# A change to a kernel

A Trainium2 kernel in Tile. Each change is traced through the code before it is run; then its result is given, and at the end why.

## The inputs

From the reference program:

~~~python
D_MODEL = 1024
BATCH = 1
SEQ = 512
DEPTH = 1
CTX_LEN = 256
GRID_W = 64
HY_WIDTH = 512
HY_BANDS = 16
HY_EMB = 2 * HY_BANDS + 1
HY_FILTER_ORDER = 64
HY_DECAY_TARGET = 1e-2
HY_DECAY_SHORT = 0.3
HY_DECAY_LONG = 1.5
RW_HEADS = 8
RW_HEAD = 64
RW_WIDTH = RW_HEADS * RW_HEAD
LORA_W = 64
LORA_A = 64
LORA_G = 128
RW_LN_EPS = 64e-5
SCAN_DIRECTIONS = (False, True)
HY_COLS = 3 * HY_WIDTH
RW_COLS = 3 * RW_WIDTH + LORA_W + LORA_A + LORA_G
GATE_COLS = 2 * D_MODEL
IN_COLS = HY_COLS + RW_COLS + GATE_COLS
RW_SPLITS = (RW_WIDTH, 2 * RW_WIDTH, 3 * RW_WIDTH, 3 * RW_WIDTH + LORA_W, 3 * RW_WIDTH + LORA_W + LORA_A)
STATE_LO = RW_WIDTH
STATE_HI = 3 * RW_WIDTH + LORA_W + LORA_A
N_EXPERTS = 16
D_EXPERT = 2048
EC_CAPACITY = 2
NORM_EPS = 1e-6
kernel_name = 'hyena_rwkv7_ec_moe_diffusion_block'
~~~

The reference program's inputs, by name, type and shape:

~~~text
x: float32 [1, 512, 1024]
c: float32 [1, 1024]
ctx: float32 [1, 256, 1024]
c_ctx: float32 [1024]
mod_w: float32 [1, 1024, 6144]
mod_b: float32 [1, 6144]
norm1_pre: float32 [1, 1024]
norm1_post: float32 [1, 1024]
norm2_pre: float32 [1, 1024]
norm2_post: float32 [1, 1024]
w_in: float32 [1, 1024, 5376]
hy_conv_w: float32 [1, 3, 1536]
hy_conv_b: float32 [1, 1536]
hy_ffn_w1: float32 [1, 33, 64]
hy_ffn_b1: float32 [1, 64]
hy_ffn_w2: float32 [1, 64, 64]
hy_ffn_b2: float32 [1, 64]
hy_ffn_w3: float32 [1, 64, 1024]
hy_freq: float32 [1, 64]
hy_bias: float32 [1, 512]
hy_proj: float32 [1, 512, 1024]
rw_mu: float32 [1, 2, 1792]
rw_w0: float32 [1, 2, 512]
rw_w_up: float32 [1, 2, 64, 512]
rw_a0: float32 [1, 2, 512]
rw_a_up: float32 [1, 2, 64, 512]
rw_g_up: float32 [1, 128, 512]
rw_k_k: float32 [1, 512]
rw_k_a: float32 [1, 512]
rw_r_k: float32 [1, 8, 64]
rw_ln_g: float32 [1, 512]
rw_ln_b: float32 [1, 512]
rw_proj: float32 [1, 512, 1024]
w_out: float32 [1, 1024, 1024]
router_w: float32 [1, 1024, 16]
exp_w1: float32 [1, 16, 1024, 2048]
exp_w3: float32 [1, 16, 1024, 2048]
exp_w2: float32 [1, 16, 2048, 1024]
~~~

## The kernel

This version passes the check below. Parts that the changes do not touch are left out, as marked.

~~~python
import math
from contextlib import ExitStack
import numpy as np
import concourse.bass as bass
import concourse.tile as tile
from concourse import mybir
F32 = mybir.dt.float32
F32R = mybir.dt.float32r
BF16 = mybir.dt.bfloat16
AF = mybir.ActivationFunctionType
ALU = mybir.AluOpType
AX = mybir.AxisListType
PSUM = bass.MemoryType.PSUM
P = 128
D = 1024
T = 512
CT = 256
S = T + CT
HYW = 512
HY = 1536
RW = 1792
NE = 16
CAP = 64
DF = 2048
KD = D // P
C = 64
NCH = S // C
NCC = CT // C
BASE = 16
NM0 = 4
NST = 1
MLAG = 1
NW0 = 16
NWM = (0, 8, 0, 0, 0, 0, 0, 0)
HB = (0, 1) * 4
PJO = ((1, 0), (0, 1))
HPB = 300
NPW = 256
NRAW = 2
NW3 = 2
NGT = 5
EWS = ((0,), (0,), (0,))
NMW, NW2, NWH = 2, 5, 3
FW = 72 + 64 + 2 * HYW
DECAY = -math.exp(-0.5) / 2.0
EPS = 1e-6
EPS_LN = 64e-5
NMS, NAR, NBK, NUV, NBT = (3, 2), 3, 1, 2, 2
WORDS = {"k3": 3 * T}
TWO = {"w1": 2, "ta": 2, "gs": 2}
ROWS = [("c", 8), ("c_ctx", 8), ("norm1_pre", 8), ("rw_mu", 28), ("rw_w0", 8), ("rw_a0", 8), ("rw_k_k", 4),
        ("rw_k_a", 4), ("rw_r_k", 4), ("rw_ln_g", 4), ("rw_ln_b", 4), ("hy_bias", 4), ("norm2_pre", 8),
        ("hy_conv_w", 36), ("hy_conv_b", 12), ("mod_b", 48)]
ROWSPLIT = 12
def row_places():
    at, place, t = 0, {}, 0
    for n, (name, k) in enumerate(ROWS):
        if n == ROWSPLIT:
            t, at = 1, 0
        place[name] = (t, at, k)
        at += k
    return place
PLACE = row_places()
def tables():
# ... lines 65 to 75 left out
    def off(b, rows, cols):
        return (rows // (2 * b) == cols // (2 * b)) & (rows // b % 2 == 0) & (cols // b % 2 == 1)
# ... lines 78 to 89 left out
    kc["cmask"] = cm
    at, where, parts = 0, {}, []
    for n, a in kc.items():
        where[n] = (at, a.shape[1])
        at += a.shape[1]
        parts.append(a)
    kcon = np.concatenate(parts, 1).astype(f)
    tt = np.concatenate([np.arange(0, T, 2), np.arange(1, T, 2)])
    ff = np.concatenate([np.arange(T // 2), np.arange(T - 1, T // 2 - 1, -1)])
# ... lines 99 to 115 left out
WHERE, TABLES = tables()
# ... lines 117 to 139 left out
class Plan:
    def __init__(self, nc):
        self.on, self.ops, self.open, self.nc = False, [], None, nc
        self.last = {}
    def engine(self, name):
        real, plan = getattr(self.nc, name), self
        class Proxy:
            def __getattr__(self, what):
                f = getattr(real, what)
                if not plan.on:
                    return f
                return lambda *a, **k: plan.add(name, what, f, a, k)
        return Proxy()
    def cut(self):
        self.open = None
    @staticmethod
    def region(ap):
        lo, hi = 0, 0
        for s, n in list(ap.ap)[1:]:
            lo, hi = lo + min(0, s * (n - 1)), hi + max(0, s * (n - 1))
        if str(ap.space).endswith(bass.MemoryType.DRAM):
            return ap.tensor.name, 0, 1, 0, 1 << 40, True
        w, n = ap.ap[0]
        p, f = ap.offset // w, ap.offset % w
        return ap.tensor.name, p, p + n, f + lo, f + hi + 1, False
# ... lines 165 to 207 left out
        self.ops.append(dict(e=engine, calls=[call], cost=cost, lat=lat, reads=reads, writes=writes))
        return None
    def run(self, tc):
# ... lines 211 to 218 left out
            def after(j, full):
                if j != i:
                    o["pred"][j] = o["pred"].get(j, False) or full
# ... lines 222 to 252 left out
        while any(ready.values()):
# ... lines 254 to 264 left out
            o["at"] = s
            order.append(o)
            for j in o["succ"]:
                p = ops[j]
                p["from"] = max(p["from"], s + o["cost"] + (0.0 if p["e"] == o["e"] == "tensor" else o["lat"]))
                left[j] -= 1
                if not left[j]:
                    ready.setdefault(p["e"], []).append(p)
        self.span = max(free.values())
        with tc.manual_schedule():
# ... lines 275 to 278 left out
def program(nc, tc, I, out, dbg=None):
    ctx = ExitStack()
    plan = Plan(nc)
    V, G, A, TE, SY = (plan.engine(e) for e in ("vector", "gpsimd", "scalar", "tensor", "sync"))
    cut = plan.cut
    def dump(name, ap):
        if dbg and name in dbg:
            SY.dma_start(out=dbg[name], in_=ap)
    def mm(*a, **k):
        return TE.matmul(*a, **k)
    def act(out, in_, func, bias=0.0, scale=1.0, accum=None):
        kw = {} if accum is None else {"accum_out": accum}
        if func == AF.Copy:
            return A.activation(out, in_, func, scale=scale, **kw)
        return A.activation(out, in_, func, bias=bias, scale=scale, **kw)
    def tt(e, out, a, b, op):
        e.tensor_tensor(out, a, b, op=op)
    def stt(out, a, s, b, op0, op1):
        V.scalar_tensor_tensor(out, a, s, b, op0=op0, op1=op1)
    def ts(e, out, a, s1, s2=None, op0=ALU.mult, op1=None):
        kw = {} if op1 is None else {"op1": op1}
        e.tensor_scalar(out, a, s1, s2, op0=op0, **kw)
    def parts(hi, lo, raw, e=V):
        act(hi, raw, AF.Copy)
        tt(e, lo, raw, hi, ALU.subtract)
    cp = ctx.enter_context(tc.tile_pool(name="const", bufs=1))
    raws = ctx.enter_context(tc.tile_pool(name="raw", bufs=NRAW))
    zl = cp.tile([P, P], BF16, name="zl")
    V.memset(zl, 0.0)
    def raw_tile(name):
        return raws.tile([P, 1024], F32, tag="raw", name=name)
    kcon = cp.tile([P, TABLES["k_con"].shape[1]], F32, name="kcon")
    def K(name, n=None):
        a, w = WHERE[name]
        return kcon[:, a:a + w]
    ident = K("ident")
    def transpose(out, in_, n=P):
        TE.transpose(out, in_, ident[0:n, 0:n])
    cols = cp.tile([P, 2, P], F32, name="cols")
    def col(name, i=0, n=1):
        t, a, k = PLACE[name]
        return cols[:, t, a + i:a + i + n]
    mcol = cp.tile([P, 4, KD, 2], F32, name="mcol")
    modA = cp.tile([P, 2, KD, 2], F32, name="modA")
    par = cp.tile([P, 64], F32, name="par")
    hinv = cp.tile([P, 4], F32, name="hinv")
    m_d = tc.dram_tile([2, D], F32, name="m_d")
    g_d = tc.dram_tile([16, P, T], F32, name="g_d")
    h_d = tc.dram_tile([2, P, KD, T // 2], F32, name="h_d")
    vt_d = tc.dram_tile([4, S, P], F32, name="vt_d")
    u_d = tc.dram_tile([4, P, T], F32, name="u_d")
    y_d = tc.dram_tile([4, P, T], F32, name="y_d")
    rings = {}
    def turns(key, make, n):
        r = rings.setdefault(key, [[], 0])
        if len(r[0]) < n:
            r[0].append(make(f"{key}_{len(r[0])}"))
        r[1] += 1
        return r[0][(r[1] - 1) % n]
    cz_d = tc.dram_tile([12, P, S], F32, name="cz_d")
    k3_d = tc.dram_tile([4, P, 3, S], F32, name="k3_d")
    w_in = I["w_in"]
    with ExitStack() as t1:
        ps = t1.enter_context(tc.tile_pool(name="ps", bufs=1, space=PSUM))
        def bank(tag, bufs, name):
            return ps.tile([P, 512], F32, tag=tag, bufs=bufs, name=name)
        def pmm(name):
            return bank("mm", 1, name)
        def pfl(name):
            return bank("fl", 1, name)
        def pump(n, bk, after):
            zw = zl.rearrange("p (a b) -> p a b", a=1).to_broadcast([P, NPW // P, P])
            with tc.issue_after(after.ins) if after else ExitStack():
                for _ in range(n):
                    mm(bk[:, 256:256 + NPW].rearrange("p (a b) -> p a b", b=P), zl, zw, start=True, stop=True)
        turn = [0]
        def pxx(name):
            turn[0] += 1
            return (pmm, pfl, lambda n: bank("sc", 2, n), lambda n: bank("st", 2, n), lambda n: bank("sc", 2, n),
                    lambda n: bank("st", 2, n))[turn[0] % 6](name)
        tw = t1.enter_context(ExitStack())
        tp = tw.enter_context(tc.tile_pool(name="t1", bufs=1))
        we = t1.enter_context(ExitStack())
        wp = we.enter_context(tc.tile_pool(name="wp", bufs=1, side="right"))
        def columns(o, name, hp):
            w = raw_tile(f"w_{name}").rearrange("p (k f) -> p k f", k=KD)
            SY.dma_start(out=w, in_=w_in[o // P])
            h = wp.tile([P, KD, P], F32R, tag="wh", bufs=NWH, name=f"wh_{name}")
            l = wp.tile([P, KD, P], F32R, tag="wl", bufs=NWH, name=f"wl_{name}")
            parts(h, l, w)
            return h, l
        filler = [raw_tile]
        def project(pt, w, src):
            n = src[0].shape[2]
            for k in range(KD):
                mm(pt[:, :n], w[0][:, k, :], src[0][:, k, :], start=k == 0, stop=False)
            for i, j in PJO:
                for k in range(KD):
                    last = mm(pt[:, :n], w[i][:, k, :], src[j][:, k, :], start=False, stop=(i, j) == PJO[1] and k == KD - 1)
            return last
        def taps(dst, pt, n, before, centre, after, bias=0.0):
            act(dst, pt[:, :n], AF.Identity, bias=bias, scale=centre)
            stt(dst[:, 1:n], pt[:, 0:n - 1], before, dst[:, 1:n], ALU.mult, ALU.add)
            stt(dst[:, 0:n - 1], pt[:, 1:n], after, dst[:, 0:n - 1], ALU.mult, ALU.add)
        def rw_col(pt, dst, w, m, src):
            last = project(pt, w, src)
            taps(dst, pt, src[0].shape[2], col("rw_mu", m), par[:, m:m + 1], col("rw_mu", 14 + m))
            return last
        early_w, stage = [], []
        sc = tp.tile([P, KD, 32], F32, name="sc")
        sg = tp.tile([P, T], F32, name="sg")
        lw = tp.tile([P, S], F32, name="lw")
        def mod_tiles(n):
            ws = []
            for kh in range(2):
                if early_w:
                    pool, tag = early_w[0]
                    size = 2048 if tag in ("hca", "hcb") else 4096
                    if not stage:
                        t_ = pool.tile([P, size], F32, tag=tag, name=f"mw{n}{kh}")
                        stage.extend(t_[:, 1024 * i:1024 * (i + 1)] for i in range(size // 1024))
                    w = stage.pop(0)
                    if not stage:
                        early_w.pop(0)
                else:
                    w = filler[0](f"mw{n}{kh}")
# ... lines 405 to 408 left out
        def mod_both(n, v, ws):
# ... lines 410 to 415 left out
            mp = ep.tile([P, 256], F32, tag="mp", bufs=2, name=f"mp{n}")
# ... lines 417 to 423 left out
        def mod_sum(n):
            ws = mod_tiles(n)
            for k in range(4):
                act(ws[k], ws[k], AF.Copy, scale=sc[:, k, 0:1])
                stt(ws[k], ws[k + 4], sc[:, k + 4, 0:1], ws[k], ALU.mult, ALU.add)
            for k in range(2):
                tt(G, ws[k], ws[k], ws[k + 2], ALU.add)
            acc = pc_.tile([P, 256], F32, tag="acc", bufs=MLAG + 1, name=f"acc{n}")
            tt(G, acc, ws[0], ws[1], ALU.add)
            return acc
        def mod_columns(n, v, acc):
            pc = bank("lv", 1, f"pc{n}")
            for i in range(2):
                mm(pc[:, i:i + 1], acc[:, i * P:(i + 1) * P], K("ones"), start=True, stop=True)
            o = (n % 4) * 2
            tt(V, mcol[:, v, o:o + 2, 0], pc[:, 0:2], col("mod_b", 2 * n, 2), ALU.add)
        def mod_row(n, i, acc):
            b = tp.tile([1, 256], F32, tag="mb", name=f"mb{n}")
            SY.dma_start(out=b, in_=I["mod_b"][0:1, n * 256:(n + 1) * 256])
            pc = bank("lv", 1, f"pc{n}")
            mm(pc[0:1, 0:256], K("ones"), acc, start=True, stop=True)
            tt(V, b, pc[0:1, 0:256], b, ALU.add)
            SY.dma_start(out=m_d[i:i + 1, (n % 4) * 256:(n % 4 + 1) * 256], in_=b)
        p1 = t1.enter_context(ExitStack())
        pc_ = p1.enter_context(tc.tile_pool(name="pc", bufs=1))
        with ExitStack() as e1:
            ep = e1.enter_context(tc.tile_pool(name="early", bufs=1))
            early_w += [(pc_, t_) for t_ in ("ha", "hb", "hca", "hcb", "Hs")]
            kt = ep.tile([P, T + HYW + 4], F32, name="kt")
            fw = ep.tile([64, FW], F32, name="fw")
            A.dma_start(out=cols, in_=I["cols"])
            A.dma_start(out=fw, in_=I["filt"])
            A.dma_start(out=kt[:33, 0:T], in_=I["k_t"][:33, 0:T])
            A.dma_start(out=kt[:, T:], in_=I["k_t"][:, T:])
            xt = ep.tile([P, 6, D], F32, name="xt")
            MORD = (0, 4, 1, 5, 2, 6, 3, 7)
            mw = {}
# ... lines 461 to 469 left out
            f1 = pc_.tile([P, 4, HYW], F32, tag="RR", name="f1")
            fs_ = pc_.tile([P, 4, HYW], F32, tag="II", name="fs_")
            th = ep.tile([P, 16], F32, name="th")
            cc = col("c", 0, 16)
            G.memset(sc, 0.0)
            act(th[:, 0:16], cc, AF.Tanh, scale=0.5)
            stt(th[:, 0:16], th[:, 0:16], 1.0, cc, ALU.add, ALU.mult)
            ts(V, sc[:, :, 0], th[:, 0:8], 0.5)
            ts(V, sc[:, :, 1], th[:, 8:16], 0.5)
            for n in range(4):
                act(fs_[:, n, :], kt[:, T:T + HYW], AF.Exp, scale=kt[:, T + HYW + n:T + HYW + n + 1])
            mu0, mu1 = col("rw_mu", 0, 14), col("rw_mu", 14, 14)
            tt(V, par[:, 0:14], mu0, mu1, ALU.add)
# ... lines 483 to 486 left out
            for slot, r in ((0, slice(64, 128)), (1, slice(0, 64))):
                ts(V, par[r, 30 + 8 * slot:34 + 8 * slot], ka[r], 0.5)
                ts(V, par[r, 34 + 8 * slot:38 + 8 * slot], ka[r], -0.5, 1.0, ALU.mult, ALU.add)
            rk = col("rw_r_k", 0, 4)
            tt(V, par[:, 46:50], ka, rk, ALU.mult)
            stt(par[:, 50:54], rk, 2.0, par[:, 46:50], ALU.mult, ALU.subtract)
            ts(V, par[:, 46:50], par[:, 46:50], 0.5)
            V.memset(par[:, 54:55], EPS)
            V.memset(par[:, 55:56], EPS_LN)
            hT = [pc_.tile([P, KD, T], F32R, tag=f"h{t_}", name=f"h{t_}") for t_ in "ab"]
            hTc = [pc_.tile([P, KD, CT], F32R, tag=f"hc{t_}", name=f"hc{t_}") for t_ in "ab"]
            ss = ep.tile([P, 8], F32, name="ss")
            junk = ep.tile([P, D], BF16, name="junk")
            for n in range(6):
                act(junk, xt[:, n, :], AF.Square, accum=ss[:, n:n + 1])
                if n not in (3, 5):
                    continue
                r = slice(0, 4) if n == 3 else slice(4, 6)
                act(ss[:, r], ss[:, r], AF.Sqrt, bias=par[:, 54:55], scale=1.0 / D)
                V.reciprocal(ss[:, r], ss[:, r])
                for m in range(r.start, r.stop):
# ... lines 508 to 513 left out
                    stt(modA[:, 0, f, z], mcol[:, 1, f, z], 1.0, col("norm1_pre", 2 * i, 2), ALU.add, ALU.mult)
            for k in range(KD):
                ph = bank("st", 2, f"ph{k}")
                for n in range(4):
                    transpose(ph[:, n * P:(n + 1) * P], xt[:, n, k * P:(k + 1) * P])
                act(hT[0][:, k, :], ph, AF.Identity, bias=mcol[:, 0, k, 0:1], scale=modA[:, 0, k, 0:1])
                hraw = ep.tile([P, T], F32, tag="hraw", bufs=3, name=f"hraw{k}")
                ts(V, hraw, ph, modA[:, 0, k, 0:1], mcol[:, 0, k, 0:1], ALU.mult, ALU.add)
                tt((V, G)[HB[k]], hT[1][:, k, :], hraw, hT[0][:, k, :], ALU.subtract)
                SY.dma_start(out=h_d[:, :, k].rearrange("h p t -> p h t"), in_=hraw.rearrange("p (h t) -> p h t", h=2))
            for k in range(KD):
                pc = bank("st", 2, f"phc{k}")
                for n in range(2):
                    transpose(pc[:, n * P:(n + 1) * P], xt[:, 4 + n, k * P:(k + 1) * P])
                hc = ep.tile([P, CT], F32, tag="hc", bufs=2, name=f"hc{k}")
                ts(V, hc, pc[:, :CT], modA[:, 0, k, 1:2], mcol[:, 0, k, 1:2], ALU.mult, ALU.add)
                parts(hTc[0][:, k, :], hTc[1][:, k, :], hc, G)
            if dbg and "hT" in dbg:
                for k in range(KD):
                    dd = ep.tile([P, T], F32, tag="fv", name=f"dd{k}")
                    tt(V, dd, hT[0][:, k, :], hT[1][:, k, :], ALU.add)
                    SY.dma_start(out=dbg["hT"][:, k, :], in_=dd)
            hid = kt[:33, 0:T]
            wgt = fw[:33, 0:64]
            MAGIC = 1.5 * 2.0 ** 23
# ... lines 539 to 541 left out
            for lay in range(2):
                pf = pmm(f"pf{lay}")
                mm(pf[:64, :], wgt, hid, start=True, stop=True)
                v = ep.tile([64, T], F32, tag="ab", bufs=2, name=f"fv{lay}")
                kk_ = ep.tile([64, T], F32, tag="f0", bufs=2, name=f"fk{lay}")
# ... lines 547 to 552 left out
                hid = ep.tile([64, T], F32, tag="fh", bufs=2, name=f"fh{lay}")
                act(hid, v, AF.Sin)
                wgt = fw[:, 72:136]
            asum = pc_.tile([P, HYW], F32, tag="asum", name="asum")
            for n in range(4):
                f0 = ep.tile([P, HYW], F32, tag="f0", bufs=2, name=f"f0{n}")
                for half, f in ((0, f0), (1, f1[:, n, :])):
                    pf = bank("sc", 2, f"pw{n}{half}")
                    mm(pf, hid[:, n * P:(n + 1) * P], fw[:, 136 + half * HYW:136 + (half + 1) * HYW], start=True, stop=True)
                    tt(V, f, pf, fs_[:, n, :], ALU.mult)
                    if n == 0 and half == 1:
                        V.memset(f1[0:1, 0, :], 0.0)
                    if n == 0 and half == 0:
                        act(asum, f, AF.Abs)
                    else:
                        ab = ep.tile([P, HYW], F32, tag="ab", bufs=2, name=f"ab{n}{half}")
                        act(ab, f, AF.Abs)
                        tt(G, asum, asum, ab, ALU.add)
                tt(V, fs_[:, n, :], f0, f1[:, n, :], ALU.add)
                tt(V, f1[:, n, :], f0, f1[:, n, :], ALU.subtract)
        with ExitStack() as e3:
            hp = e3.enter_context(tc.tile_pool(name="hy", bufs=1))
            u = hp.tile([P, 8, T], F32, name="u")
            filler[0] = lambda name: hp.tile([P, 1024], F32, tag="mw", bufs=NMW, name=name)
            todo, summed = list(range(8, 24)), []
            def mods():
                if todo:
                    n = todo.pop(0)
                    summed.append((n, mod_sum(n)))
            def mods_end(after):
                if len(summed) > MLAG or summed and not todo:
                    n, acc = summed.pop(0)
                    with tc.issue_after(after.ins):
                        if 12 <= n < 20:
                            mod_columns(n, n // 4 - 1, acc)
                        else:
                            mod_row(n, int(n >= 20), acc)
            Hs = pc_.tile([P, 8, HYW], F32, tag="Hs", name="Hs")
            left = [(i, q) for q in range(2) for i in range(2)]
            def spectrum():
                if left:
                    i, q = left.pop(0)
                    kh = hp.tile([P, 4, P], F32, tag="t_", bufs=1, name=f"kh{i}{q}")
# ... lines 596 to 607 left out
            eo = [hp.tile([P, 2, HYW], F32, tag=f"eo{q}", name=f"eo{q}") for q in range(2)]
            for g in range(4):
                for q in (1, 2, 0):
# ... lines 611 to 625 left out
                    zt = u[:, 4 + g, :] if q == 2 else u[:, g, :] if q == 0 else hp.tile([P, T], F32, tag="zt", bufs=2, name=f"zt{n}")
# ... lines 627 to 633 left out
                for q, fold in ((0, ALU.add), (1, ALU.subtract)):
                    f = hp.tile([P, T // 2], F32, tag="fold", bufs=1, name=f"fold{g}{q}")
# ... lines 636 to 648 left out
            def rwkv_column(m):
                w = columns(HY + P * m, f"c{m}", hp)
                mods()
                cz = hp.tile([P, S], F32, tag="cz", bufs=2, name=f"cz{m}")
# ... lines 653 to 656 left out
                if m >= 4:
                    if m >= 8:
                        SY.dma_start(out=cz_d[m], in_=cz)
                        vt = hp.tile([P, 6, P], F32, tag="vt", name=f"vt{m}")
                        for a, b in ((0, 4), (4, 6)):
                            pv = pxx(f"pv{m}{a}")
                            for i in range(a, b):
                                transpose(pv[:, (i - a) * P:(i - a + 1) * P], cz[:, i * P:(i + 1) * P])
                            act(vt[:, a:b].rearrange("p n c -> p (n c)"), pv[:, 0:(b - a) * P], AF.Copy)
                        SY.dma_start(out=vt_d[m - 8].rearrange("(n p) c -> p n c", p=P), in_=vt)
                    else:
                        g = m - 4
                        kk = hp.tile([P, S], F32, tag="kk", name=f"kk{g}")
                        nv = hp.tile([P, S], F32, tag="nv", name=f"nv{g}")
                        act(kk, cz, AF.Square, scale=col("rw_k_k", g))
                        for a, b in ((0, CT), (CT, S)):
                            pn = pxx(f"pn{g}{a}")
                            mm(pn[:, :b - a], K("bones"), kk[:, a:b], start=True, stop=True)
                            ts(V, nv[:, a:b], pn[:, :b - a], 1e-24, None, ALU.max)
                        act(nv, nv, AF.Sqrt)
                        V.reciprocal(nv, nv)
                        stt(kk, cz, col("rw_k_k", g), nv, ALU.mult, ALU.mult)
                        SY.dma_start(out=k3_d[g][:, 0], in_=kk)
                        for n, (x0, x1) in ((1, (kk, cz)), (2, (cz, kk))):
                            SY.dma_start(out=k3_d[g][0:64, n], in_=x0[0:64])
                            SY.dma_start(out=k3_d[g][64:128, n], in_=x1[64:128])
                else:
                    SY.dma_start(out=cz_d[m][:, CT:], in_=cz[:, CT:])
            for m in (4, 8, 5, 9, 6, 10, 7, 11, 0):
                rwkv_column(m)
            kf = pc_.tile([P, 2, 2 * T], F32, tag="hca", name="kf")
            SY.dma_start(out=kf, in_=I["k_f"].rearrange("(n p) f -> p n f", p=P))
            ki = pc_.tile([P, 4, T], F32, tag="hcb", name="ki")
            SY.dma_start(out=ki, in_=I["k_i"].rearrange("(n p) f -> p n f", p=P))
            if dbg and "H" in dbg:
                SY.dma_start(out=dbg["H"].rearrange("q p f -> p q f"), in_=Hs)
            RR = pc_.tile([P, 4, HYW], F32, tag="RR", name="RR")
            II = pc_.tile([P, 4, HYW], F32, tag="II", name="II")
            for f in range(4):
                if f < 3:
                    rwkv_column(1 + f)
                pe, po = pxx(f"pE{f}"), pxx(f"pO{f}")
                for pt, q in ((pe, 0), (po, 1)):
                    for n in range(2):
                        mm(pt, kf[:, n, q * T + f * P:q * T + (f + 1) * P], eo[q][:, n, :], start=n == 0, stop=n == 1)
                t_ = hp.tile([P, 2, HYW], F32, tag="t_", name=f"t_{f}")
                tt(V, RR[:, f, :], pe, Hs[:, f, :], ALU.mult)
                tt(V, t_[:, 0, :], po, Hs[:, 4 + f, :], ALU.mult)
                tt(V if f == 3 else G, RR[:, f, :], RR[:, f, :], t_[:, 0, :], ALU.add)
                tt(V, II[:, f, :], po, Hs[:, f, :], ALU.mult)
                tt(V, t_[:, 1, :], pe, Hs[:, 4 + f, :], ALU.mult)
                tt(V if f == 3 else G, II[:, f, :], II[:, f, :], t_[:, 1, :], ALU.subtract)
            for g in range(4):
                pt = pxx(f"pye{g}")
                for f in range(4):
                    mm(pt[:, 0:256], RR[:, f, g * P:(g + 1) * P], ki[:, f, 0:256], start=f == 0, stop=f == 3)
                po = pxx(f"pyo{g}")
                for f in range(4):
                    mm(po[:, 0:256], II[:, f, g * P:(g + 1) * P], ki[:, f, 256:512], start=f == 0, stop=f == 3)
                yo = hp.tile([P, 256], F32, tag="fold", bufs=1, name=f"yo{g}")
                act(yo, po[:, 0:256], AF.Copy)
                yy = hp.tile([P, T], F32, tag="zt", bufs=2, name=f"yy{g}")
                tt(V, yy[:, 256:512], pt[:, 0:256], yo, ALU.add)
                tt(V, yy[:, 255::-1], pt[:, 0:256], yo, ALU.subtract)
                z = u[:, 4 + g, :]
                act(z, z, AF.Copy, scale=col("hy_bias", g))
                stt(yy, yy, hinv[:, g:g + 1], z, ALU.mult, ALU.add)
                tt(V, yy, yy, u[:, g, :], ALU.mult)
                SY.dma_start(out=u_d[g], in_=yy)
                if dbg and "yhy" in dbg:
                    SY.dma_start(out=dbg["yhy"][:, g, :], in_=yy)
        p1.close()
        we.close()
        with ExitStack() as e2:
            rp = e2.enter_context(tc.tile_pool(name="rw", bufs=1, reuse_waits="tile"))
            fwd_seq = list(range(NCH))
            bwd_seq = list(range(NCC - 1, -1, -1)) + list(range(NCH - 1, NCC - 1, -1))
            seqs = (fwd_seq, bwd_seq)
            HR = (slice(0, 64), slice(64, 128))
            def buf(key, shape, n=1):
                size = math.prod(shape[1:])
                t = turns(key, lambda name: rp.tile([P, WORDS.get(key, size)], F32, name=name), TWO.get(key, n))[:, 0:size]
                if len(shape) == 2:
                    return t
                d = "abcdef"[:len(shape) - 1]
                return t.rearrange(f"p ({' '.join(d)}) -> p {' '.join(d)}", **dict(zip(d[1:], shape[2:])))
            free = {"sc": ["sc", "sc", "mm"], "st": ["st", "st"], "lv": ["lv"], "ya": ["ya"], "fl": ["fl"]}
            sbank = lambda key, n, name: turns("ps" + key, lambda name: bank(free[key][0], free[key].count(free[key][0]), name)
                                               if len(rings["ps" + key][0]) < 2 else bank("mm", 1, name), len(free[key]))
            smm = lambda name: sbank("sc", 2, name)
            sfl = lambda name: sbank("fl", 1, name)
            N_d = [tc.dram_tile([32, C + 1, C], F32, name=f"N_d{n}") for n in range(2)]
            X_d = [tc.dram_tile([64, 2, 33, 32], F32, name=f"X_d{n}") for n in range(2)]
            zx = buf("k3", [P, 3 * T])
            G.memset(zx, 0.0)
            for x_d in X_d:
                f = x_d.shape[0] * 2 * 33 * 32 // P
                SY.dma_start(out=x_d.rearrange("m a s t -> (m a s t)").rearrange("(p f) -> p f", p=P), in_=zx[:, 0:f])
            xfs = [rp.tile([P, 2, 2, 4, C], F32, name=f"xf{i}") for i in range(2)]
            for xf in xfs:
                G.memset(xf, 0.0)
            def blocks(dram, first, n, width=C):
                return bass.AP(dram.tensor, dram.offset + first * (width + 1) * width,
                               [[BASE * (width + 1), n * width // BASE], [width, BASE], [1, BASE]])
            us = [rp.tile([P, 2, P], F32, name=f"us{g}") for g in range(4)]
            for g in range(4):
                SY.dma_start(out=us[g], in_=I["ups"][g])
            def gates(i, half, h):
                pt = sfl(f"pgate{half}{i}")
                for n in range(2):
                    o = HY + RW + ((i + n) % 2) * D + ((i + n) // 2) * P
                    w = turns("raw", raw_tile, NRAW).rearrange("p (k f) -> p k f", k=KD)
                    SY.dma_start(out=w, in_=w_in[o // P])
                    for k in range(KD):
                        mm(pt[:, 256 * n:256 * n + 256], w[:, k, :], h[:, k, :], start=k == 0, stop=k == KD - 1)
                        if k % 2:
                            cut()
                t_ = buf("stg", [P, T], NST)
                act(t_, pt, AF.Tanh, scale=0.5)
                SY.dma_start(out=g_d[i:i + 2, :, half * 256:half * 256 + 256].rearrange("n p t -> p n t"),
                             in_=t_.rearrange("p (n t) -> p n t", n=2))
            bs = [rp.tile([P, T], F32, name=f"bs{g}") for g in range(4)]
            Y = [rp.tile([P, 2, T], F32, name=f"Y{i}") for i in range(2)]
            for key, shape in (("hh", [P, KD, T // 2]), ("stg", [P, T]), ("gm2", [P, P]), ("v8", [P, 8])):
                buf(key, shape)
            state = [None, None]
            plan.on = True
            def both(ap, bt):
                if bt == 0:
                    return ap.rearrange("p (a c t) -> p a c t", a=1, t=C).to_broadcast([P, 2, 4, C])
                ap = ap.rearrange("p (a c t) -> p a c t", a=2, t=C)
                return ap if bt == 1 else ap[:, ::-1]
            def pieces(u):
                sg, bt, nm = u["sg"], u["bt"], u["nm"]
                AA = u["AA"] = buf("AA", [P, 2, 2, 4, C], NAR)
                AR = u["AR"] = buf("AR", [P, 2, 2, 4, C], NAR) if bt else None
                BK = u["BK"] = buf("BK", [P, 2, 2, 4, 2, C], NBK)
                F = u["F"] = buf("F", [P, 4, 2, 2], 3)
                FE = u["FE"] = buf("FE", [P, 2, 2], 3)
                n = T if bt else CT
                b4 = lambda t: t.rearrange("p a (c t) -> p a c t", t=C)
                for gi in range(2):
# ... lines 799 to 811 left out
                    for i, dst in enumerate((w1, ta)):
                        for d in range(2):
                            b0 = 14 + 8 * i + 4 * d + g
                            act(dst[:, d], pus[i][:, CT * d:CT * (d + 1)], AF.Tanh, bias=par[:, b0:b0 + 1], scale=0.5)
                    flat = lambda t: t.rearrange("p a t -> p (a t)")
                    ts(V, flat(w1), flat(w1), 1.0, None, ALU.add)
# ... lines 818 to 825 left out
                    tt(G, F[:, 0:3, gi, 1], g3[:, 6:3:-1, C - 1], gm[:, 7:4:-1], ALU.add)
                    act(F[:, 0:3, gi, :], F[:, 0:3, gi, :], AF.Exp, scale=DECAY)
                    act(F[:, 3, gi, 0:1], g3[:, 3, C - 1:C], AF.Exp, scale=DECAY)
                    act(F[:, 3, gi, 1:2], gm[:, 4:5], AF.Exp, scale=DECAY)
                    if bt:
                        act(FE[:, gi, 0:1], gm[:, 0:1], AF.Exp, scale=DECAY)
                        act(FE[:, gi, 1:2], g3[:, 7, C - 1:C], AF.Exp, scale=DECAY)
                    b_ = bs[g].rearrange("p (a t) -> p a t", a=2)
                    if bt == 1:
# ... lines 835 to 840 left out
                    for d, (x1, x2, sgn) in enumerate(xs_):
                        act(E1[:, d], x1[:, d], AF.Exp, scale=sgn)
                        act(E3[:, d], x2[:, d], AF.Exp, scale=-sgn)
                    tt(V, AA[:, gi], both(k3[:, 0], bt), b4(E1), ALU.mult)
                    if bt:
# ... lines 846 to 869 left out
            def scores(u, part):
                nm, AR, BK = u["nm"], u["AR" if part else "AA"], u["BK"]
                M = [buf(f"M{h}{part}", [P, 2, 2, 4, C], NMS[part]) for h in range(2)]
# ... lines 873 to 892 left out
            def inverses(u):
# ... lines 894 to 901 left out
                F_, B_ = slice(0, n), slice(n, 2 * n)
# ... lines 903 to 907 left out
                def contract(out_, sizes, x, y):
                    p_ = pr[0:2 * n, 0:math.prod(sizes)].rearrange("p (a b c) -> p a b c", b=sizes[1], c=sizes[2])
                    tt(V, p_, x, y, ALU.mult)
                    V.tensor_reduce(out=out_, in_=p_, axis=AX.X, op=ALU.add)
# ... lines 912 to 923 left out
            def levels(u):
                nm, M, x_d = u["nm"], u["MA"], u["X_d"]
                XX = buf("XX", [P, 2, 4, 4, 32])
                PP = buf("PP", [P, 2, 2, 4, 32])
                P2 = buf("P2", [P, 2, 4, 32])
                XF = u["X"] = u["xf"]
                R = [[slice(64 * h + 32 * a, 64 * h + 32 * a + 32) for a in range(2)] for h in range(2)]
                FC = (slice(0, 32), slice(32, 64))
# ... lines 932 to 939 left out
                def each(fn):
                    for gi in range(2):
                        for j in range(4):
                            for h in range(2):
                                for a in range(2):
                                    fn(R[h][a], h, a, gi, j)
                def m32(out_, lhs, rhs, r, c):
                    mm(out_, lhs, rhs, start=True, stop=True, tile_position=(r.start, c.start))
# ... lines 948 to 990 left out
            def values(u):
                nm, sg, bt, BK = u["nm"], u["sg"], u["bt"], u["BK"]
                UV = u["UV"] = [buf(f"UV{h}", [P, 2, 2, 4, C], NUV) for h in range(2)]
                BT = u["BT"] = buf("BT", [P, 2, 2, 4, P], NBT)
# ... lines 995 to 1010 left out
            def steps(u):
                nm, sg, bt = u["nm"], u["sg"], u["bt"]
                M, X, UV, BT, AA, AR, F = (u[n] for n in ("MA", "X", "UV", "BT", "AA", "AR", "F"))
# ... lines 1014 to 1022 left out
                for j in range(4):
# ... lines 1024 to 1056 left out
                    if bt:
                        yb = sbank("ya", 1, f"yb{nm}{j}")
                        for gi, d, h in quad:
                            mm(four(yb)[HR[h], gi, d], UV[h][:, gi, d, j], u["MR"][h][:, gi, d, j],
                               start=gi == 0 and d == 0, stop=False)
                        cut()
                        for gi, d, h in quad:
                            mm(four(yb)[HR[h], gi, d], old[HR[h], gi, d], AR[HR[h], gi, d, lc[d]], start=False,
                               stop=gi == 1 and d == 1)
                        c0, c1 = (seqs[d][4 * bt + j] - NCC for d in range(2))
                        y_ = Y[sg]
# ... lines 1068 to 1070 left out
                        else:
                            tt(V, y_, four(yb), y_, ALU.add)
                        cut()
                state[sg] = st
            def epilogue(g):
                y = Y[g // 2][:, g % 2]
                if dbg and "ysum" in dbg:
                    SY.dma_start(out=dbg["ysum"][:, g, :], in_=y)
                pep = lambda n: sbank("sc", 2, f"{n}{g}")
                gup = buf("gm2", [P, P])
                SY.dma_start(out=gup, in_=I["rw_g_up"][0][:, g * P:(g + 1) * P])
                pm_ = pep("pmu")
                mm(pm_, K("bones"), y, start=True, stop=True)
                stt(y, pm_, -1.0 / C, y, ALU.mult, ALU.add)
                cut()
                sq = buf("rz", [P, T])
                act(sq, y, AF.Square)
                pm_ = pep("pva")
                for i in range(4):
                    mm(pm_[:, 2 * i:2 * i + 2], sq[:, i * P:(i + 1) * P], K("bones")[:, 0:65:64], start=True, stop=True)
                cut()
                v8 = buf("v8", [P, 8])
                act(v8, pm_[:, 0:8], AF.Sqrt, bias=par[:, 55:56], scale=1.0 / C)
                V.reciprocal(v8, v8)
                vw = buf("E3", [P, 8, C])
                A.copy(out=vw, in_=v8.rearrange("p (h a) -> p h a", a=1).to_broadcast([P, 8, C]))
                vw = vw.rearrange("p h c -> p (h c)")
                pm_ = pep("pvb")
                for i in range(4):
                    mm(pm_[:, i * P:(i + 1) * P], vw[:, i * P:(i + 1) * P], ident, start=True, stop=True)
                cut()
                tt(V, y, pm_, y, ALU.mult)
                ts(V, y, y, col("rw_ln_g", g), col("rw_ln_b", g), ALU.mult, ALU.add)
                tt(G, y, y, bs[g], ALU.add)
                pg = pep("pg")
                mm(pg, gup, sg, start=True, stop=True)
                cut()
                stt(y, pg, 0.5, y, ALU.mult, ALU.mult)
                SY.dma_start(out=y_d[g], in_=y)
                if dbg and "yrw" in dbg:
                    SY.dma_start(out=dbg["yrw"][:, g, :], in_=y)
            units = [dict(sg=n % 2, bt=n // 2, nm=f"{n % 2}{n // 2}", N_d=N_d[n % 2], X_d=X_d[n % 2], xf=xfs[n % 2]) for n in range(6)]
# ... lines 1113 to 1115 left out
                    stage(scores, n + 1, 1)
                stage(values, n + 1)
                stage(pieces, n + 2)
                stage(scores, n + 2, 0)
                stage(inverses, n + 2)
                stage(levels, n + 1)
                stage(steps, n)
            for g in range(4):
                epilogue(g)
            for half in range(2):
                hh = buf("hh", [P, KD, T // 2])
                SY.dma_start(out=hh, in_=h_d[half])
                for i in range(0, 16, 2):
                    gates(i, half, hh)
            plan.run(tc)
            ts(V, modA[:, 1, :, 0], mcol[:, 3, :, 0], 1.0, None, ALU.add)
            tt(V, modA[:, 1, :, 0], modA[:, 1, :, 0], col("norm2_pre", 0, 8), ALU.mult)
            dump("mcol", mcol)
        tw.close()
    w2p = ctx.enter_context(tc.tile_pool(name="w2p", bufs=NW2, side="right", reuse_waits="tile"))
    slots, chunks = [w2p], [0]
    def wchunk(name):
        pool = slots[chunks[0] % len(slots)]
        chunks[0] += 1
        return pool.tile([P, 4096], F32, tag="w2", name=name)
    t2 = ctx.enter_context(ExitStack())
    ps = t2.enter_context(tc.tile_pool(name="ps2", bufs=1, space=PSUM))
    def bank(tag, bufs, name):
        return ps.tile([P, 512], F32, tag=tag, bufs=bufs, name=name)
    xp = t2.enter_context(tc.tile_pool(name="xp", bufs=1, side="right", reuse_waits="tile"))
    xs = xp.tile([P, 4096], F32, tag="w2", name="xs").rearrange("p (n d) -> p n d", n=4)
    mp = t2.enter_context(tc.tile_pool(name="moe", bufs=1, reuse_waits="tile"))
    xn = mp.tile([P, 4, D], F32, name="xn")
    sm = mp.tile([P, 4, 8], F32, name="sm")
    rt = mp.tile([P, KD, NE], F32, name="rt")
    x1_d = tc.dram_tile([4, P, D], F32, name="x1_d")
    def halves(w, k, name, hl):
        src = w.rearrange("(k p) f -> p k f", p=P)
        f = src.shape[2]
        n = max(1, 1024 // f)
        hl = [x.bitcast(F32R).rearrange("p (k f) -> p k f", k=k) for x in hl]
        for i in range(0, k, n):
            raw = raws2().rearrange("p (k f) -> p k f", k=n)
            SY.dma_start(out=raw, in_=src[:, i:i + n])
            parts(hl[0][:, i:i + n], hl[1][:, i:i + n], raw)
        return hl
    def mm3(pt, lhs, rhs, steps, first=True, last=True):
        for i, (a, b) in enumerate(steps):
            mm(pt, lhs[0][a], rhs[0][b], start=first and i == 0, stop=False)
            mm(pt, lhs[0][a], rhs[1][b], start=False, stop=False)
            cut()
        for i, (a, b) in enumerate(steps):
            mm(pt, lhs[1][a], rhs[0][b], start=False, stop=last and i == len(steps) - 1)
            if i % 2:
                cut()
    with ExitStack() as e4:
        op = e4.enter_context(tc.tile_pool(name="op", bufs=1, reuse_waits="tile"))
        rings.clear()
        mixT = [op.tile([P, KD, T], F32R, name=f"mix{t_}") for t_ in "hl"]
        m2row = op.tile([P, D], F32, name="m2row")
        yh = [[op.tile([P, 4, T], F32R, name=f"y{t_}{q}") for t_ in "hl"] for q in range(2)]
        rtm = op.tile([P, 2, KD, NE], F32, name="rtm")
        rts = op.tile([P, NE], F32, name="rts")
        all1 = op.tile([P, P], F32, name="all1")
        lg = mp.tile([P, 4, NE], F32, name="lg")
        wk = [wchunk(f"wk{i}") for i in range(NW2)]
        first = xn.rearrange("p n d -> p (n d)").rearrange("p (k t) -> p k t", t=T)
        pxx = lambda: turns("px", lambda name: bank(("h1", "h3")[int(name[-1]) % 2], 2, name), 4)
        rows2 = [raw_tile(f"raw2_{i}") for i in range(NRAW)]
        passes = [0]
        def raws2():
            passes[0] += 1
            some = [xs[:, n, :] for n in range(4)] + rows2 if passes[0] < 13 else rows2
            return some[passes[0] % len(some)]
        half = lambda: turns("gt", lambda name: op.tile([P, T], F32, name=name), NGT)
        tr = lambda: turns("tr", lambda name: bank("tr", 2, name), 2)
        pl = bank("so", 1, "pl")
        plan.on = True
# ... lines 1194 to 1214 left out
        SY.dma_start(out=rt, in_=I["router_w"][0].rearrange("(k p) e -> p k e", p=P))
# ... lines 1216 to 1221 left out
        pt = tr()
# ... lines 1223 to 1225 left out
        def project_out(n, ks, first, last):
            for q in range(2):
                if first:
                    outs[n, q] = pxx()
                mm3(outs[n, q], mixT, wo[q], [((slice(None), k, slice(n * P, (n + 1) * P)), (slice(None), k)) for k in ks], first, last)
# ... lines 1231 to 1267 left out
    mp = t2.enter_context(tc.tile_pool(name="moe2", bufs=1, reuse_waits="tile"))
    mo = mp.tile([P, 4, D], F32, name="mo")
    posm = mp.tile([NE, T], F32, name="posm")
    affT = mp.tile([NE, T], F32, name="affT")
    w3p = t2.enter_context(tc.tile_pool(name="w3p", bufs=NW3, reuse_waits="tile"))
    slots[:] = [w2p] * NW2 + [w3p] * NW3 + [xp]
    chunks[0] = 0
    sx = mp.tile([P, 4, 3], F32, name="sx")
# ... lines 1276 to 1282 left out
    pt = bank("tr", 2, "pta")
# ... lines 1284 to 1287 left out
    m8 = mp.tile([NE, 8], F32, name="m8")
# ... lines 1289 to 1294 left out
    one = mp.tile([NE, T], F32, tag="ye", bufs=2, name="one")
# ... lines 1296 to 1301 left out
    pt = bank("tr", 2, "ptp")
    for n in range(4):
        transpose(pt[:, n * NE:(n + 1) * NE], posm[:, n * P:(n + 1) * P], NE)
    posT = mp.tile([P, 4, NE], F32, name="posT")
    V.tensor_copy(posT, pt[:, 0:4 * NE].rearrange("p (n e) -> p n e", n=4))
    for q in range(NE // 2):
        OH = mp.tile([P, 4, 2, CAP], F32, tag="OH", bufs=2, name=f"OH{q}")
# ... lines 1309 to 1322 left out
        sel = mp.tile([NE, 2, CAP], F32, tag="sel", bufs=2, name=f"sel{q}")
# ... lines 1324 to 1326 left out
        mm(pb, sel, affT, start=True, stop=True)
        gb = mp.tile([P, T], F32, tag="gb", name=f"gb{q}")
        act(gb, pb, AF.Copy)
        pb = bank("tr", 2, f"pbq{q}")
        mm(pb, sel, posm, start=True, stop=True)
        oT = mp.tile([P, T], F32, tag="oT", bufs=2, name=f"oT{q}")
        stt(oT, pb, K("iota"), gb, ALU.is_equal, ALU.mult)
        ye = mp.tile([P, D], F32, tag="ye", bufs=2, name=f"ye{q}")
        for e1 in range(2):
            e = 2 * q + e1
            py = bank("py", 1, f"py{e}")
            for b in range(4):
# ... lines 1339 to 1351 left out
                hd = mp.tile([P, 256], F32, tag="hd", bufs=2, name=f"hd{e}{b}")
# ... lines 1353 to 1357 left out
                hT_ = mp.tile([P, 256], F32, tag="hT_", bufs=2, name=f"hT{e}{b}")
# ... lines 1359 to 1397 left out
        SY.dma_start(out=out[0, n * P:(n + 1) * P, :], in_=fo[n])
    ctx.close()
_PLAIN = ['x', 'ctx', 'mod_b', 'norm1_post', 'norm2_post', 'hy_proj', 'rw_g_up', 'rw_proj', 'w_out', 'router_w']
def kernel(**inputs):
# ... lines 1402 to 1407 left out
    for name, a in arrays.items():
        I[name[3:]] = nc.dram_tensor(name, a.shape, mybir.dt.from_np(a.dtype), kind="ExternalInput").ap()
    out = nc.dram_tensor("out_0", (1, T, D), F32, kind="ExternalOutput").ap()
# ... lines 1411 to 1415 left out
~~~

## The check

Each version is built for the chip and then run in the instruction-level simulator with its race detector on. The run must end, and the outputs must be finite and agree with the reference within bounds. A version can fail by a data race, a semaphore race, a deadlock, NaN or inf, wrong values, a read of memory that it has not written, or a refusal by the build. The simulator fills memory that was never written with NaN and refuses most reads of bytes that still belong to an earlier tile. Tile gives a tile its slot at its first write; tiles of one tag take their slots in the order in which the code first writes them, while other ready work may be reordered; a deadlock over slots is found when the kernel is built.

## Change 1, to the kernel above

~~~diff
--- before.py
+++ after.py
@@ -45,7 +45,7 @@
 DECAY = -math.exp(-0.5) / 2.0
 EPS = 1e-6
 EPS_LN = 64e-5
-NMS, NAR, NBK, NUV, NBT = (3, 2), 3, 1, 2, 2
+NMS, NAR, NBK, NUV, NBT = (3, 1), 2, 1, 1, 1
 WORDS = {"k3": 3 * T}
 TWO = {"w1": 2, "ta": 2, "gs": 2}
 ROWS = [("c", 8), ("c_ctx", 8), ("norm1_pre", 8), ("rw_mu", 28), ("rw_w0", 8), ("rw_a0", 8), ("rw_k_k", 4),
@@ -324,7 +324,6 @@
     hinv = cp.tile([P, 4], F32, name="hinv")
     m_d = tc.dram_tile([2, D], F32, name="m_d")
     g_d = tc.dram_tile([16, P, T], F32, name="g_d")
-    h_d = tc.dram_tile([2, P, KD, T // 2], F32, name="h_d")
     vt_d = tc.dram_tile([4, S, P], F32, name="vt_d")
     u_d = tc.dram_tile([4, P, T], F32, name="u_d")
     y_d = tc.dram_tile([4, P, T], F32, name="y_d")
@@ -448,7 +447,7 @@
         pc_ = p1.enter_context(tc.tile_pool(name="pc", bufs=1))
         with ExitStack() as e1:
             ep = e1.enter_context(tc.tile_pool(name="early", bufs=1))
-            early_w += [(pc_, t_) for t_ in ("ha", "hb", "hca", "hcb", "Hs")]
+            early_w += [(tp if len(t_) == 2 and t_ != "Hs" else pc_, t_) for t_ in ("ha", "hb", "hca", "hcb", "Hs")]
             kt = ep.tile([P, T + HYW + 4], F32, name="kt")
             fw = ep.tile([64, FW], F32, name="fw")
             A.dma_start(out=cols, in_=I["cols"])
@@ -493,7 +492,7 @@
             ts(V, par[:, 46:50], par[:, 46:50], 0.5)
             V.memset(par[:, 54:55], EPS)
             V.memset(par[:, 55:56], EPS_LN)
-            hT = [pc_.tile([P, KD, T], F32R, tag=f"h{t_}", name=f"h{t_}") for t_ in "ab"]
+            hT = [tp.tile([P, KD, T], F32R, tag=f"h{t_}", name=f"h{t_}") for t_ in "ab"]
             hTc = [pc_.tile([P, KD, CT], F32R, tag=f"hc{t_}", name=f"hc{t_}") for t_ in "ab"]
             ss = ep.tile([P, 8], F32, name="ss")
             junk = ep.tile([P, D], BF16, name="junk")
@@ -520,7 +519,6 @@
                 hraw = ep.tile([P, T], F32, tag="hraw", bufs=3, name=f"hraw{k}")
                 ts(V, hraw, ph, modA[:, 0, k, 0:1], mcol[:, 0, k, 0:1], ALU.mult, ALU.add)
                 tt((V, G)[HB[k]], hT[1][:, k, :], hraw, hT[0][:, k, :], ALU.subtract)
-                SY.dma_start(out=h_d[:, :, k].rearrange("h p t -> p h t"), in_=hraw.rearrange("p (h t) -> p h t", h=2))
             for k in range(KD):
                 pc = bank("st", 2, f"phc{k}")
                 for n in range(2):
@@ -761,23 +759,24 @@
             us = [rp.tile([P, 2, P], F32, name=f"us{g}") for g in range(4)]
             for g in range(4):
                 SY.dma_start(out=us[g], in_=I["ups"][g])
-            def gates(i, half, h):
-                pt = sfl(f"pgate{half}{i}")
-                for n in range(2):
-                    o = HY + RW + ((i + n) % 2) * D + ((i + n) // 2) * P
-                    w = turns("raw", raw_tile, NRAW).rearrange("p (k f) -> p k f", k=KD)
-                    SY.dma_start(out=w, in_=w_in[o // P])
-                    for k in range(KD):
-                        mm(pt[:, 256 * n:256 * n + 256], w[:, k, :], h[:, k, :], start=k == 0, stop=k == KD - 1)
-                        if k % 2:
-                            cut()
+            gw = [[rp.tile([P, 4, P], F32R, name=f"gw{t_}{q}") for t_ in "hl"] for q in range(2)]
+            def gates(i):
+                pt = sfl(f"pgate{i}")
+                w = turns("raw", raw_tile, NRAW).rearrange("p (k f) -> p k f", k=KD)
+                SY.dma_start(out=w, in_=w_in[(HY + RW + i % 2 * D + i // 2 * P) // P])
+                for q in range(2):
+                    parts(gw[q][0], gw[q][1], w[:, 4 * q:4 * q + 4], G)
+                    for a, b in ((0, 0), (0, 1), (1, 0)):
+                        for k in range(4):
+                            mm(pt, gw[q][a][:, k, :], hT[b][:, 4 * q + k, :], start=q + a + b + k == 0, stop=q == a == 1 and k == 3)
+                            if k % 2:
+                                cut()
                 t_ = buf("stg", [P, T], NST)
                 act(t_, pt, AF.Tanh, scale=0.5)
-                SY.dma_start(out=g_d[i:i + 2, :, half * 256:half * 256 + 256].rearrange("n p t -> p n t"),
-                             in_=t_.rearrange("p (n t) -> p n t", n=2))
+                SY.dma_start(out=g_d[i], in_=t_)
             bs = [rp.tile([P, T], F32, name=f"bs{g}") for g in range(4)]
             Y = [rp.tile([P, 2, T], F32, name=f"Y{i}") for i in range(2)]
-            for key, shape in (("hh", [P, KD, T // 2]), ("stg", [P, T]), ("gm2", [P, P]), ("v8", [P, 8])):
+            for key, shape in (("stg", [P, T]), ("gm2", [P, P]), ("v8", [P, 8])):
                 buf(key, shape)
             state = [None, None]
             plan.on = True
@@ -1122,11 +1121,8 @@
                 stage(steps, n)
             for g in range(4):
                 epilogue(g)
-            for half in range(2):
-                hh = buf("hh", [P, KD, T // 2])
-                SY.dma_start(out=hh, in_=h_d[half])
-                for i in range(0, 16, 2):
-                    gates(i, half, hh)
+            for i in range(16):
+                gates(i)
             plan.run(tc)
             ts(V, modA[:, 1, :, 0], mcol[:, 3, :, 0], 1.0, None, ALU.add)
             tt(V, modA[:, 1, :, 0], modA[:, 1, :, 0], col("norm2_pre", 0, 8), ALU.mult)
~~~

### Trace

1. The diff, hunk by hunk.
   - Constants: `NMS` goes (3, 2) to (3, 1), `NAR` 3 to 2, `NUV` 2 to 1, `NBT` 2 to 1. `NBK` stays 1. These are the ring depths of keys `M0`/`M1` part 1, `AA`, `AR`, `UV0`/`UV1`, `BT`.
   - The DRAM tile `h_d` goes.
   - `early_w` takes tags "ha" and "hb" from `tp` instead of `pc_`.
   - `hT` (two F32R tiles [P, 8, 512]) moves from `pc_` to `tp`.
   - The store of `hraw` to `h_d` goes.
   - `gates` is rewritten: four F32R tiles `gw`, 16 passes over full T, operands from `hT`, one PSUM bank "fl" per pass.
   - The ring `hh` is no longer created.
   - The last loop calls `gates(i)` for i in 0..15.

2. SBUF in the `rw` phase. Does keeping `hT` overflow?
   - Added: `hT` is 2 × 8 × 512 × 4 = 32768 bytes. `gw` is 4 × 4 × 128 × 4 = 8192. Together 40960.
   - Removed: one `M{h}1` for each h, 2 × 1024 × 4 = 8192; one `AA` and one `AR`, 8192; one `UV0` and one `UV1`, 8192; one `BT`, 2 × 2 × 4 × 128 × 4 = 8192; `hh`, 8 × 256 × 4 = 8192. Together 40960.
   - Net zero, so this phase needs what it needed before. In the early and `hy` phases the 32768 bytes only change pool.

3. Tag bookkeeping. Can a weight tile and `hT` end up in different slots?
   - For "ha" and "hb", length 2 and not "Hs" gives `tp`. "hca" and "hcb" have length 3 and "Hs" is excluded, so those keep `pc_`.
   - The `mod_tiles` staging still uses 4096 floats for "ha", the size of an `hT` tile. Both users of each tag are in `tp`, and the pool's release waits cover the reuse.

4. Lifetime of `hT`. `p1.close()` ends `pc_` before the `rw` phase, while `tw.close()` comes after `plan.run(tc)`, so `tp` is open throughout the gates. The writers are `act(hT[0][:, k, :], ph, ...)` and `tt((V, G)[HB[k]], hT[1][:, k, :], hraw, hT[0][:, k, :], ...)` for k = 0..7, covering all eight slabs. No printed line writes them afterwards.

5. The new `gates`.
   - At i = 0 the column is HY + RW + 0; at i = 7 it is D + 3P; at i = 15 it is D + 7P. The old line with even i and n in 0, 1 gave the same offset for `g_d[i + n]`, so the rows match.
   - `start` is true only when q = a = b = k = 0. `stop` needs q = 1, a = 1, k = 3, and a = 1 comes only with b = 0, the last matmul. That is 24 matmuls in one group, 512 fp32 columns, exactly one bank.
   - Both operands are F32R in SBUF. `parts(..., G)` runs the copy on ScalarE and the subtraction on GpSimd, all in SBUF, which both may access.
   - `gw[q]` is written before its matmuls and rewritten at the next i. The plan records these reads and writes and adds the order. The group computes hi·hi + hi·lo + lo·hi, a finer split of the same product.
   - `g_d[i]` is stored whole, [P, 512] into [P, 512]. The printed code has no remaining use of `h_d`.

6. What a ring depth means. `buf` calls `turns`, which returns `r[0][(r[1] - 1) % n]`: the same physical tile every n calls, with no new tile or version. The plan receives operations in program order and can only preserve the order between accesses of a region. So if a later unit's writes are issued in the code before an earlier unit's reads, the earlier unit reads the later unit's bytes. How many units are live at once under each key?

7. The unit order. The printed tail of the loop is `stage(scores, n + 1, 1)`, `stage(values, n + 1)`, `stage(pieces, n + 2)`, `stage(scores, n + 2, 0)`, `stage(inverses, n + 2)`, `stage(levels, n + 1)`, `stage(steps, n)`. The lines defining `stage` and the loop head are left out, but the arguments show the unit each stage serves. `steps` reads `"MA", "X", "UV", "BT", "AA", "AR", "F"` and `u["MR"]` of unit n, after all the others.

8. Key `AA`, depth 2. Every unit calls `buf("AA", ..., NAR)` once in `pieces`.
   - Units 0, 1, 2, 3, 4, 5 get slots 0, 1, 0, 1, 0, 1.
   - At n = 0, `pieces` of unit 2 writes slot 0 through `tt(V, AA[:, gi], both(k3[:, 0], bt), b4(E1), ALU.mult)`. Then `steps` of unit 0 takes `AA` of unit 0, the same slot.
   - At n = 3, unit 5 overwrites slot 1 before `steps(3)`. At n = 4 and 5 no further unit exists.
   - With depth 3 the slots were 0, 1, 2, 0, 1, 2, and unit n survived until its `steps`.

9. Key `AR`, depth 2. Only units with bt nonzero take one: units 2, 3, 4, 5 get slots 0, 1, 0, 1. At n = 2, `pieces` of unit 4 writes slot 0. Then `steps(2)` issues `mm(four(yb)[HR[h], gi, d], old[HR[h], gi, d], AR[HR[h], gi, d, lc[d]], ...)` on the factors of unit 4. Units 2 and 4 share sg 0 but have bt 1 and bt 2, so other chunks. The output `Y` is built from the wrong receptance factors.

10. Keys `UV` and `BT`, depth 1. At n = 0, `values` of unit 1 takes the only `UV0`, `UV1` and `BT` before `steps(0)` reads them. Unit 1 has sg 1, so it holds other heads. At n = 2 the printed read `UV[h][:, gi, d, j]` for `yb` uses unit 3's values. At n = 5 no `values` overwrites, so only the last unit keeps its own `BT`.

11. Part 1 of `scores`, depth 1. At n = 2, `scores(unit 3, 1)` rewrites the `MR` tiles, and `steps(2)` then reads `u["MR"][h][:, gi, d, j]` with unit 3's scores. Part 0 keeps depth 3 and is consistent for n, n + 1, n + 2. The unchanged depth 3 of `F` and `FE` matches the same liveness.

12. Would the failure appear as a race, a hang or an unwritten read? The plan orders writes and reads of each region in the recorded order, so the accesses are ordered, only with the wrong content. The tiles are persistent and fully written, so there is no stale-tile refusal, and no pool slot is awaited, so no cycle. Overflow from mismatched decay factors is conceivable, but the overwriting data are ordinary finite factors of another unit, and `epilogue` normalises `Y`. Finite wrong numbers are more likely.

13. Forecast. The gate rewrite, the pool move and the space sum close. The shortened rings do not: in every schedule that keeps the recorded order, `steps` reads `AA`, `AR`, `UV`, `BT` and `MR` of a later unit. The RWKV branch should be wrong by far more than rounding, and this feeds the output and routing. Wrong values are expected first, with NaN a minor alternative.

Verdict before the run: it gives wrong values (chance of passing: 4 in 100).

### Result

The version produced NaN or inf.

~~~text
NonfiniteError: dt.float32@Y0_2438_set:[[1024, 128], [1, 512]]_acted has 32537 nonfinite elements, 49.64752197265625%
~~~

## Trying a fix

Steps 8 to 11 found this. `Y0`, which the message names, is where `steps` of sg 0 accumulates; mismatched factors likely overflow rather than stay finite. A repair must issue `steps` of a unit before later stages reuse its slots; deeper rings would cost the freed space.

~~~diff
--- before.py
+++ after.py
@@ -1119,5 +1119,6 @@
                 stage(inverses, n + 2)
                 stage(levels, n + 1)
-                stage(steps, n)
+                cut()
+                stage(steps, n + 1)
             for g in range(4):
                 epilogue(g)
~~~

Each unit's `steps` now follows its own `levels`, before the next iteration's `scores` part 1, `values` and `pieces`. Depth 2 suffices for `AA` and `AR`, and depth 1 for `MR`, `UV` and `BT`. SBUF totals stay. The left-out loop head likely guards out-of-range units, as `values` and `pieces` already need. Remaining risks are a left-out ring shared between stages and the gate rewrite, whose outputs the NaN hid; both look small. Chance of passing: 84 in 100.

The patched version passed the check.

The run bears out that issuing `steps(n + 1)` at the loop's end, before the next iteration's stages, lets the short rings hold; nothing was run on a chip. The fault is cured, and the freed space and the gate rewrite stay. The next unit's writes into a ring of depth 1 now wait for the reads of those bytes by `steps`. That out-of-range units are skipped was a guess at left-out lines. `cut()` was not tried alone. No other printed place needs mending.

## Why change 1 failed

By `turns`, a ring's depth must cover every unit whose writes into the ring are issued from a slot's write to its last read; the plan orders accesses but keeps no old version. Before the change, depths of three and two covered that span with `steps` issued last. A chip would compute with the same overwritten factors, so it would be harmed; whether it also overflows is not run.

The form of failure likely follows from decay factors built as matching pairs, `scale=sgn` and `scale=-sgn`, which cancel only within one unit. `DECAY` is about -0.303 and `w1` plus 1 reaches 2; if the left-out lines sum `w1` over the steps of a chunk, the exponents grow with the steps and the factors can be large. Mismatched factors reach the carried state and can multiply the error until fp32 overflows. No run isolates this growth.

The trace in hindsight. Steps 6 to 11 found the cause, and the bytes of step 2 recount correctly. Step 12 chose the wrong form of failure: "the overwriting data are ordinary finite factors of another unit, and `epilogue` normalises `Y`". It assumed that finite factors give finite results.

The printed code spoke against this. `act(E1[:, d], x1[:, d], AF.Exp, scale=sgn)` and `act(E3[:, d], x2[:, d], AF.Exp, scale=-sgn)` take exponentials with scales of opposite sign, and `state[sg] = st` carries a mismatch from unit to unit, so it can compound. The normalisation cannot help: it reads `Y` after the recurrence, and `act(sq, y, AF.Square)` widens the range. Step 13 therefore ranked NaN too low.

Step 5's "a finer split of the same product" is loose: the new gates leave out lo·lo, so they approximate the product, and the patched run shows the result within the bounds.

To carry over. When ring depths are cut, count the units that write into a key's ring from one unit's write to its last read, and see whether moving the reader earlier makes the depth suffice. If stale factors come from exponentials meant to cancel and feed a carried state, bound the growth before forecasting finite wrong values.
